# A change to a kernel

A Trainium2 kernel in Tile. Each change is traced through the code before it is run; then its result is given, and at the end why.

## The inputs

From the reference program:

~~~python
D_MODEL = 2048
BATCH = 1
SEQ = 256
DEPTH = 1
A_HEADS = 4
A_DK = 256
A_DV = 512
B_HEADS = 16
B_DK = 128
B_DV = 128
CONV_K = 5
CHUNK = 64
N_BRANCH = 2
D_FF = -(-8 * D_MODEL // (3 * 256)) * 256
EPS = 1e-6
ADA_SCALE = 0.5
A_QK = A_HEADS * A_DK
A_V = A_HEADS * A_DV
B_QKV = 2 * B_HEADS * B_DK + B_HEADS * B_DV
B_V = B_HEADS * B_DV
IN_SIZES = (
    A_QK,
    A_QK,
    A_V,
    A_V,
    2 * A_HEADS,
    2 * A_HEADS,
    B_QKV,
    B_V,
    2 * B_HEADS,
    2 * B_HEADS,
    N_BRANCH * D_MODEL,
)
IN_SPLITS = tuple(int(s) for s in np.cumsum(IN_SIZES)[:-1])
D_IN = int(sum(IN_SIZES))
kernel_name = 'hybrid_mlstm_gdn_bidir_block'
_drawn_inputs = setup_inputs
def setup_inputs(seed: int = 0) -> dict:
    key = jax.random.key(seed)
    ks = jax.random.split(key, 24)
    f32 = jnp.float32
    nrm = lambda k, shape, s: jax.random.normal(k, shape, f32) * s
    gain = lambda k, shape: 1.0 + 0.02 * jax.random.normal(k, shape, f32)
    dt = jnp.exp(jax.random.uniform(ks[10], (DEPTH, 2, B_HEADS), f32, np.log(1e-3), np.log(1e-1)))
    return {
        'x': nrm(ks[0], (BATCH, SEQ, D_MODEL), 1.0),
        'c': nrm(ks[1], (BATCH, D_MODEL), 1.0),
        'ada_w': nrm(ks[2], (DEPTH, D_MODEL, 6 * D_MODEL), ADA_SCALE * D_MODEL ** -0.5),
        'ada_b': nrm(ks[3], (DEPTH, 6 * D_MODEL), 0.02),
        'norm_mix_w': gain(ks[4], (DEPTH, D_MODEL)),
        'w_in': nrm(ks[5], (DEPTH, D_MODEL, D_IN), D_MODEL ** -0.5),
        'mlstm_b_i': nrm(ks[6], (DEPTH, 2, A_HEADS), 0.1),
        'mlstm_b_f': jnp.linspace(3.0, 6.0, A_HEADS, dtype=f32) + nrm(ks[7], (DEPTH, 2, A_HEADS), 0.1),
        'mlstm_norm_w': gain(ks[8], (DEPTH, A_V)),
        'gdn_conv_w': nrm(ks[9], (DEPTH, CONV_K, B_QKV), CONV_K ** -0.5),
        'gdn_A_log': jnp.log(jax.random.uniform(ks[11], (DEPTH, 2, B_HEADS), f32, 1.0, 16.0)),
        'gdn_dt_bias': dt + jnp.log(-jnp.expm1(-dt)),
        'gdn_norm_w': gain(ks[12], (DEPTH, B_V)),
        'w_branch_a': nrm(ks[13], (DEPTH, A_V, D_MODEL), A_V ** -0.5),
        'w_branch_b': nrm(ks[14], (DEPTH, B_V, D_MODEL), B_V ** -0.5),
        'w_out': nrm(ks[15], (DEPTH, D_MODEL, D_MODEL), D_MODEL ** -0.5),
        'norm_ffn_w': gain(ks[16], (DEPTH, D_MODEL)),
        'w_gate_up': nrm(ks[17], (DEPTH, D_MODEL, 2 * D_FF), D_MODEL ** -0.5),
        'w_down': nrm(ks[18], (DEPTH, D_FF, D_MODEL), D_FF ** -0.5),
        'norm_final_w': gain(ks[19], (D_MODEL,)),
    }
def setup_inputs(seed=0):
    import zlib
    import numpy as np
    out = dict(_drawn_inputs(seed))
    spreads = {}
    factors = {'norm_mix_w': 8.0,
     'mlstm_b_i': 8.0,
     'mlstm_norm_w': 8.0,
     'gdn_A_log': 3.093,
     'gdn_norm_w': 8.0,
     'norm_ffn_w': 8.0,
     'norm_final_w': 2.913}
    for name, (base, spread) in spreads.items():
        noise = np.random.default_rng([zlib.crc32(name.encode()), seed]).standard_normal(out[name].shape)
        drawn = base * np.exp(spread * noise) if base else spread * noise
        out[name] = __import__('jax').numpy.asarray(drawn.astype(out[name].dtype))
    for name, factor in factors.items():
        out[name] = (out[name] * factor).astype(out[name].dtype)
    return out
~~~

## The kernel

This version passes the check below. Parts that the changes do not touch are left out, as marked.

~~~python
from contextlib import ExitStack
import numpy as np
import concourse.bass as bass
import concourse.tile as tile
from concourse import mybir
from concourse._compat import with_exitstack
F32 = mybir.dt.float32
F32R = mybir.dt.float32r
AF = mybir.ActivationFunctionType
ALU = mybir.AluOpType
PSUM = bass.MemoryType.PSUM
P = 128
T = 256
D = 2048
KB = D // P
EPS = 1e-6
NH_A, DK_A, DV_A = 4, 256, 512
NH_B, DK_B = 16, 128
FF = 5632
FB = FF // P
KD = 11
GRP = 4
N0 = 4 + 3 * GRP
PK_ADAB = 0
PK_NMIX = 96
PK_NFFN = 112
PK_MNW = 128
PK_GNW = 144
PK_CONV = 160
PK_GB = 400
PK_ALOG = 401
PK_N = 402
CS_D = 0
CS_ID = 128
CS_SGN = 384
CS_OWN = 385
CS_NEXT = 389
CS_HALF = 393
CS_EVEN = 395
CS_ODD = 396
CS_N = 397
@with_exitstack
def hybrid_block(ctx: ExitStack, tc: tile.TileContext, xr, nfr, crow, pk_d, cst_d, ada2, ada4, win0, winb, wint, wba, wbb, wo, wgu, wd, out, dbg=None):
    nc = tc.nc
    V, S, G, PE = nc.vector, nc.scalar, nc.gpsimd, nc.tensor
    def pool(stack, name, bufs=1, **kw):
        return stack.enter_context(tc.tile_pool(name=name, bufs=bufs, **kw))
    cp = pool(ctx, "cp")
    st = pool(ctx, "st")
# ... lines 50 to 53 left out
    crp = pool(ctx, "crp")
    bigA = pool(sa, "bigA", 2, side="right")
    def big(p, dt, name):
        return p.tile([P, KB, T], dt, tag="b16", name=name)
    def order(ins, yes=True):
        return tc.keep_in_program_order(ins) if yes else ins
    def gps(name):
        return g_ps.tile([P, 512], F32, tag="g", name=name)
    row_c = crp.tile([P, D + 2], F32, name="crow")
    pk = cp.tile([P, PK_N], F32, name="pk")
    cst = cp.tile([P, CS_N], F32, name="cst")
    cp.tile([P, 20], F32, name="edge")
    c1 = st.tile([1, D], F32, tag="raw", bufs=3, name="c1")
    S.dma_start(c1, crow.unsqueeze(0))
    S.dma_start(cst[:, CS_ID : CS_ID + P], cst_d[:, CS_ID : CS_ID + P])
    pkn = cp.tile([P, KB], F32, name="pkn")
    S.dma_start(pkn, pk_d[:, PK_NMIX : PK_NFFN])
    S.dma_start(cst[:, CS_SGN:], cst_d[:, CS_SGN:])
    ident = cst[:, CS_ID : CS_ID + P]
    sgn = cst[:, CS_SGN : CS_SGN + 1]
    ones = cp.tile([P, P], F32, name="ones")
    V.memset(ones, 1.0)
    ones1 = ones[:, 0:1]
    onesr = cp.tile([P, P], F32R, name="onesr")
    V.tensor_copy(onesr, ones)
    mods = cp.tile([P, 2, 2, KB], F32R, name="mods")
    epsc = cp.tile([P, 1], F32, name="epsc")
    V.memset(epsc, EPS)
    mod = cp.tile([P, 64], F32, name="mod")
    V.memset(row_c[:, D:], 1.0)
    def c_row(g):
        pc_ = acc_ps.tile([P, 512], F32, tag="acc", name=f"crow{g}")
        order(PE.matmul(pc_, ones[0:1], c1[:, g * 512 : (g + 1) * 512], start=True, stop=True))
        order(S.activation(row_c[:, g * 512 : (g + 1) * 512], pc_, AF.Silu))
    asked, unasked, homes = [], [], [rows_p]
    def ask():
        part, b = unasked.pop(0)
        home = homes.pop(0)
        raw = home.tile([P, D], F32, tag="ada", name=f"ada{part}_{b}")
        order(nc.sync.dma_start(raw, ada4[part - 2, b]))
        asked.append([part, b, raw, home, 0])
    def add():
        part, b, raw, home, _ = asked.pop(0)
        homes.append(home)
        c = (part - 2) * KB + b
        order(V.scalar_tensor_tensor(raw, raw, 1.0, row_c[:, :D], ALU.mult, ALU.mult, accum_out=mod[:, c : c + 1]))
        if b == KB - 1:
            c, o = slice((part - 2) * KB, (part - 1) * KB), PK_ADAB + part * KB
            V.tensor_tensor(mod[:, c], mod[:, c], pk[:, o : o + KB], ALU.add)
    def ada_parts(*parts):
        unasked.extend((part, b) for part in parts for b in range(KB))
    def raw_tile(shape, name):
        return st.tile(shape, F32, tag="raw", bufs=3, name=name)
    behind = []
    def settle(keep=0, only=None):
        now = [f for f in behind if only is None or f.__name__ == only]
        for f in now[: len(now) - keep]:
            behind.remove(f)
            f()
    count, every = [0], [0]
    owed, held = [0], [False]
    beside = [False]
    def sums(n=1):
        while n and (unasked or asked):
            if not asked:
                ask()
            add()
            n -= 1
    def pump():
        count[0] += 1
        for a in asked:
            a[-1] += 1
        if every[0] and count[0] % every[0] == 0:
            owed[0] = 1
        more = bool(unasked and every[0] and homes)
        if asked and owed[0] and asked[0][-1] > 2 and not held[0]:
            owed[0] = 0
            add()
        if more:
            ask()
    def fjob(name, src, done):
        ps = acc_ps.tile([P, 512], F32, tag="acc", name=f"acc_{name}")
# ... lines 136 to 138 left out
        for k0 in range(0, KB, 8):
            wh = st.tile([P, 8, P], F32R, tag="wh", bufs=3, name=f"wh_{name}_{k0}")
            wl = st.tile([P, 8, P], F32R, tag="wl", bufs=3, name=f"wl_{name}_{k0}")
            S.activation(wh, raw[:, k0 : k0 + 8], AF.Copy)
            settle()
            order(V.tensor_tensor(wl, raw[:, k0 : k0 + 8], wh.bitcast(F32), ALU.subtract), beside[0])
            for k in range(8):
                kk = k0 + k
                PE.matmul(o, wh[:, k], woven(hh[:, kk]), start=kk == 0, stop=False)
                PE.matmul(o, wh[:, k], woven(hl[:, kk]), start=False, stop=False)
                PE.matmul(o, wl[:, k], woven(hh[:, kk]), start=False, stop=kk == KB - 1)
            pump()
            if k0:
                done(o.rearrange("p (c h) -> p h c", h=2))
            yield True
    def woven(a, n=2):
        return a.rearrange("p (h c) -> p c h", h=n)
    def tjob(name, chunks, xh, xl, done, early=0, by_token=None, steps=1, parts=((0, slice(0, 512)), (1, slice(0, 512)))):
        raws = {}
        def halves(u, k0):
            if u not in raws:
                raws[u] = raw_tile([P, 4, 512], f"raw_{name}_{u}")
                nc.sync.dma_start(raws[u], chunks[u])
            wh = st.tile([P, 2, 512], F32R, tag="wh", bufs=3, name=f"wh_{name}_{u}_{k0}")
            wl = st.tile([P, 2, 512], F32R, tag="wl", bufs=3, name=f"wl_{name}_{u}_{k0}")
            order(S.activation(wh, raws[u][:, k0 : k0 + 2], AF.Copy), early)
            settle()
            order(V.tensor_tensor(wl, raws[u][:, k0 : k0 + 2], wh.bitcast(F32), ALU.subtract), early or beside[0])
            return wh, wl
        todo = [(u, k0) for u in range(len(chunks)) for k0 in (0, 2)]
        made = []
        for i, q in enumerate(todo[:early]):
            made.append(halves(*q))
            if steps > 1 or i == early - 1:
                yield True
        ps = [acc_ps.tile([P, 512], F32, tag="acc", name=f"acc_{name}_{t}") for t in range(2)]
        last = 4 * len(chunks) - 1
        if by_token:
            todo = todo[:-2]
        for n, (u, k0) in enumerate(todo):
            wh, wl = made.pop(0) if made else halves(u, k0)
            for k in range(2):
                kk = 4 * u + k0 + k
                for t in range(2):
                    c = slice(t * P, (t + 1) * P)
                    order(PE.matmul(ps[t], xh[:, kk, c], woven(wh[:, k]), start=kk == 0, stop=False), early and steps > 1)
                    PE.matmul(ps[t], xl[:, kk, c], woven(wh[:, k]), start=False, stop=False)
                    PE.matmul(ps[t], xh[:, kk, c], woven(wl[:, k]), start=False, stop=kk == last)
            pump()
            if k0:
                if u == len(chunks) - 1:
                    done(ps)
            yield True
            if early and steps > 1:
                if n + early < len(todo):
                    made.append(halves(*todo[n + early]))
                yield True
        if by_token:
            w = [halves(len(chunks) - 1, k0) for k0 in (0, 2)]
            by_token()
            for i, (t, part) in enumerate(parts):
                if i > 1:
                    ps.append(acc_ps.tile([P, 512], F32, tag="acc", name=f"acc_{name}_{i}"))
                c = slice(t * P, (t + 1) * P)
                o = ps[i][:, : part.stop - part.start]
                for k in range(4):
                    kk = last - 3 + k
                    wh, wl = (woven(a[:, k % 2])[:, part.start // 2 : part.stop // 2] for a in w[k // 2])
                    PE.matmul(o, xh[:, kk, c], wh, start=i == 2 and not k, stop=False)
                    PE.matmul(o, xl[:, kk, c], wh, start=False, stop=False)
                    PE.matmul(o, xh[:, kk, c], wl, start=False, stop=kk == last)
                done(t, ps[i], part)
                yield True
    def run(job):
        for _ in job:
            pass
    fills = []
    def fill(n=1):
        while n and fills:
            if next(fills[0], None):
                n -= 1
            else:
                fills.pop(0)
    def split(hi, lo, v):
        S.activation(hi, v, AF.Copy)
        V.tensor_tensor(lo, v, hi.bitcast(F32), ALU.subtract)
    bT = cp.tile([P, 2, 32], F32, name="bT")
    eT = cp.tile([P, 2, 2, 8], F32, name="eT")
    mT = cp.tile([P, 2, 2, 8], F32, name="mT")
# ... lines 228 to 238 left out
    hl = big(bigA, F32R, "hl")
    evp = pool(sa, "evp", side="right")
    fr = pool(sf, "fr", side="right")
    Dm = cst[:, CS_D : CS_D + 384]
    heads, parts = {}, {}
    npad = [0]
    NB = 6
    NP_ = 4
    pads = []
    for i in range(NP_):
        pd = fr.tile([P, T + 4], F32, name=f"pad{i}")
        G.memset(pd, 0.0)
        pads.append(pd)
    als = {}
    def decay_load(h):
        al = als[h] = fr.tile([P, 2, T + 8], F32, tag="al", bufs=2, name=f"al{h}")
        order(G.memset(al[:, :, 0:8], 0.0))
        order(G.dma_start(al[:, :, 8:], alpha_d[:, h].partition_broadcast(P)))
    def gdn_conv(h, j, ps, pin=False):
        if j == 0:
            kq = fr.tile([P, 2, T], F32, tag="kq", bufs=2, name=f"kq{h}")
            vf = fr.tile([P, T], F32, tag="vf", bufs=2, name=f"vf{h}")
            parts[h] = (kq, vf)
            if h == 1:
                decay_load(h)
        kq, vf = parts[h]
        cb = (16 + h, h, 32 + h)[j]
        w = [pk[:, PK_CONV + 5 * cb + i : PK_CONV + 5 * cb + i + 1] for i in range(5)]
        pd = pads[npad[0] % NP_]
        npad[0] += 1
        if ps is not None:
            S.activation(pd[:, 2 : T + 2].rearrange("p (h c) -> p h c", h=2), ps, AF.Copy)
        settle(1)
        cv = fr.tile([P, T], F32, tag="cv", bufs=2, name=f"cv{h}_{j}")
        S.activation(cv, pd[:, 2 : T + 2], AF.Copy, scale=w[2])
        for i in (0, 1, 3, 4):
            order(V.scalar_tensor_tensor(cv, pd[:, i : i + T], w[i], cv, ALU.mult, ALU.add), pin)
        def end():
            order(S.activation(kq[:, j] if j < 2 else vf, cv, AF.Silu))
            if ps is None:
                evict(3 * h + j + 1 + NP_)
        behind.append(end)
    szs = {}
    def keep(dst, fn, name):
        def done(ps):
            ev = evp.tile([P, 2, 512], F32, tag="ev", bufs=1, name=f"ev_{name}")
            for t in range(2):
                S.activation(ev[:, t], ps[t], fn)
            S.dma_start(dst, ev)
        return done
    def keep_f(dst, name):
        def done(ps):
            ev = evp.tile([P, T], F32, tag="evf", bufs=2, name=f"ev_{name}")
            S.activation(ev.rearrange("p (h c) -> p h c", h=2), ps, AF.Copy)
            S.dma_start(dst, ev)
        return done
    def z_job(g, early=0):
        def done(ps):
            szs[g] = evp.tile([P, 2, 512], F32, tag="sz", bufs=1, name=f"sz{g}")
            for t in range(2):
                S.activation(szs[g][:, t], ps[t], AF.Silu)
        return tjob(f"z{g}", [wint[g, u] for u in range(4)], hh, hl, done, early)
    def b_job(h, j):
        return fjob(f"b{h}_{j}", winb[3 * (h - GRP) + j], lambda ps: gdn_conv(h, j, ps))
    def a_qk(h, j):
        return fjob(f"a{h}_{j}", winb[36 + 4 * h + j], keep_f(kq_d[h][j], f"a{h}_{j}"))
    def a_vo(i, h):
        return tjob(
            f"{'vo'[i]}{h}", [wint[4 + 4 * i + h, u] for u in range(4)], hh, hl,
            keep((v_d, o_d)[i][h], (AF.Copy, AF.Sigmoid)[i], f"{'vo'[i]}{h}"),
        )
    def m_job(i, g):
        return tjob(
            f"m{'ab'[i]}{g}", [wint[12 + 4 * i + g, u] for u in range(4)], hh, hl,
            keep((ma_d, mb_d)[i][g], AF.Sigmoid, f"m{'ab'[i]}{g}"),
        )
# ... lines 315 to 317 left out
    def evict(o):
        if o <= 3 * GRP:
            S.activation(pads[(o - 1) % NP_][:, 2 : T + 2], first[o], AF.Copy)
    def gates(w0, zz, first):
# ... lines 322 to 325 left out
        u = w0.tile([P, T], F32, name="u")
        order(S.activation(u, zz, AF.Abs))
        order(S.activation(u, u, AF.Exp, scale=-1.0))
        gdn_conv(0, 0, None, True)
        yield
        ea = w0.tile([P, 1], F32, name="ea")
        order(S.activation(ea, pk[:, PK_ALOG : PK_ALOG + 1], AF.Exp))
        den = w0.tile([P, T], F32, name="gden")
# ... lines 334 to 336 left out
        tr = w0.tile([P, 2, T], F32, name="tr")
# ... lines 338 to 344 left out
        s2 = w0.tile([P, T], F32, name="s2")
        V.tensor_tensor(s2, u, u, ALU.mult)
        poly = w0.tile([P, T], F32, name="poly")
# ... lines 348 to 356 left out
        sp = w0.tile([P, T], F32, name="sp")
        V.scalar_tensor_tensor(sp, zz, 0.0, poly, ALU.max, ALU.add)
        V.tensor_scalar(sp, sp, ea, -1.0, ALU.mult, ALU.mult)
        def factors():
            order(S.activation(s2[32:64], sp[32:64], AF.Exp))
            G.dma_start(alpha_d.rearrange("d h t -> (d h) t"), s2[32:64])
            decay_load(0)
# ... lines 364 to 367 left out
        mm = w0.tile([P, 2, T + 1], F32, name="mm")
        G.memset(mm[64:72], 0.0)
        R = slice(64, 72)
        V.tensor_tensor_scan(mm[R, 0, 1:], fi[R], zz[R], 0.0, ALU.add, ALU.max)
        V.tensor_tensor_scan(mm[R, 1, 0:T][:, ::-1], fi[R, ::-1], zz[R, ::-1], 0.0, ALU.add, ALU.max)
        ex = w0.tile([P, 2, 3, T], F32, name="ex")
# ... lines 374 to 379 left out
        def weights():
            order(S.activation(ex[R], ex[R], AF.Exp))
            for v in range(2):
                r0 = 64 + 4 * v
                G.dma_start(mal_d[v], ex[r0 : r0 + 4, v, 0])
# ... lines 385 to 389 left out
        ev0 = w0.tile([P, D + 2], F32, tag="ra", bufs=5, name="ev0")
# ... lines 391 to 406 left out
    with ExitStack() as s0:
        w0 = pool(s0, "w0")
        x = w0.tile([P, KB, T], F32, name="x")
        ss = w0.tile([P, 2], F32, name="ssx")
        rows = w0.tile([P, T], F32, name="rows")
        xt = []
        for t in range(2):
            xt.append(w0.tile([P, D + 2], F32, tag="ra", bufs=5, name=f"xt{t}"))
# ... lines 415 to 421 left out
        order(S.activation(ss, ss, AF.Sqrt, bias=epsc, scale=1.0 / D))
        def spans(b):
            return (slice(0, 1024), slice(1024, D + 2)) if b == KB - 1 else (slice(0, D + 2),)
        def loads(b):
            ra = [w0.tile([P, D + 2], F32, tag="ra", bufs=5, name=f"ra{b}_{i}") for i in range(2)]
            raw = st.tile([P, N0, P], F32, tag="raw", bufs=3, name=f"raw0_{b}")
            for i in range(2):
                for c in spans(b):
                    order(nc.sync.dma_start(ra[i][:, c], ada2[b, :, i, c]))
            n = 4 if b == KB - 1 else N0
            for o in range(0, N0, n):
                order(nc.sync.dma_start(raw[:, o : o + n], win0[b, :, o : o + n]))
            return ra, raw
        def scale(b, ra):
            m2 = w0.tile([P, 2, 2], F32, tag="m2", bufs=3, name=f"m2_{b}")
            summed(b, ra[0], pkn[:, b : b + 1], m2[:, 0])
            return m2
        def summed(b, rows, f, m):
            cs = spans(b)
            for i, c in enumerate(cs):
                order(V.scalar_tensor_tensor(rows[:, c], rows[:, c], f, row_c[:, c], ALU.mult, ALU.mult, accum_out=m[:, i : i + 1]))
            if len(cs) > 1:
                order(V.tensor_tensor(m[:, 0:1], m[:, 0:1], m[:, 1:2], ALU.add))
        def spread(b):
            order(V.tensor_tensor(x[:, b], x[:, b], rows, ALU.mult))
# ... lines 447 to 449 left out
        dg = w0.tile([P, T], F32, name="dgx")
# ... lines 451 to 459 left out
        prow = acc_ps.tile([P, 512], F32, tag="acc", name="prow")
        order(PE.matmul(prow[:, :T], ones, dg, start=True, stop=True))
        order(S.activation(rows, prow[:, :T], AF.Copy))
        order(S.activation(w0.tile([P, 1], F32, name="warm"), ones1, AF.Exp))
        banks = [acc_ps.tile([P, 512], F32, tag="acc", name=f"first{i}") for i in range(4)]
        banks += [gps(f"first{i}") for i in range(4, 8)]
        first = [banks[o // 2][:, (o % 2) * T : (o % 2 + 1) * T] for o in range(N0)]
        def constants():
            for c in (slice(0, CS_ID), slice(CS_ID + P, CS_SGN)):
                nc.sync.dma_start(cst[:, c], cst_d[:, c])
# ... lines 470 to 488 left out
        wh = [st.tile([P, 8, P], F32R, tag="wh", bufs=3, name=f"wh_first{i}") for i in range(2)]
        wl = [st.tile([P, 8, P], F32R, tag="wl", bufs=3, name=f"wl_first{i}") for i in range(2)]
# ... lines 491 to 499 left out
        zz = w0.tile([P, T], F32, name="zz")
# ... lines 501 to 508 left out
        for i, _ in enumerate(opened):
# ... lines 510 to 514 left out
    ccs = [bk.tile([P, 2, 2, P], F32, name=f"cc{i}") for i in range(NB)]
    R = bk.tile([P, 2, 8, 32], F32, name="R")
    X = bk.tile([P, 2, 8, 2, 32], F32, name="X")
    UL = bk.tile([P, 2, 8, P], F32, name="UL")
# ... lines 519 to 521 left out
    def gdn_phase1(h):
# ... lines 523 to 525 left out
        dec = fr.tile([P, 2, 384], F32, tag="dec", bufs=1, name=f"dec{h}")
        def decay():
            af, ab = al[:, 0, 8:], al[:, 1, 8:]
            for o, a, m in (
                (dec[:, 0, 0:256], af, Dm[:, 128:384]),
                (dec[:, 0, 256:384], af[:, P:], ident),
                (dec[:, 1, 0:256][:, ::-1], ab[:, ::-1], Dm[:, 0:256][:, ::-1]),
                (dec[:, 1, 256:384][:, ::-1], ab[:, 0:P][:, ::-1], ident[:, ::-1]),
            ):
                order(V.tensor_tensor_scan(o, a, m, 0.0, ALU.mult, ALU.add), not h)
        if h >= 2:
            decay()
        kh = fr.tile([P, 2, T], F32R, tag="kqh", bufs=1, name=f"kqh{h}")
        kl = fr.tile([P, 2, T], F32R, tag="kql", bufs=1, name=f"kql{h}")
        S.activation(kh, kq, AF.Copy)
        V.tensor_tensor(kl, kq, kh.bitcast(F32), ALU.subtract)
        sq = fr.tile([P, 2, T], F32, tag="sqkq", bufs=1, name=f"sqkq{h}")
# ... lines 543 to 554 left out
        sm = bk.tile([P, 12], F32, tag="sm", bufs=NB + 1, name=f"sm{h}")
        r4, sig, nsg = sm[:, 0:4], sm[:, 4:8], sm[:, 8:12]
        nn = fr.tile([P, 8], F32, tag="nn", bufs=2, name=f"nn{h}")
# ... lines 558 to 565 left out
        vv = bk.tile([P, 2, P], F32, tag="vv", bufs=NB, name=f"vv{h}")
        for t in range(2):
            S.activation(vv[:, t], vps[:, t * P : (t + 1) * P], AF.Copy, scale=nn[:, t : t + 1])
        mi = fr.tile([P, 4, P], F32, tag="mi", bufs=1, name=f"mi{h}")
        mb = fr.tile([P, 2, P], F32, tag="mb", bufs=1, name=f"mb{h}")
        gg = bk.tile([P, 2, P], F32, tag="gg", bufs=NB, name=f"gg{h}")
        at = bk.tile([P, 2, 384], F32, tag="at", bufs=NB, name=f"at{h}")
# ... lines 573 to 595 left out
        if g not in uus:
            uus[g] = bk.tile([64, 32, 32], F32, tag="uu", bufs=1, name=f"uu{g}")
# ... lines 598 to 609 left out
        def corners():
            for b in range(4):
                r0, c0 = 32 * b, 32 * (b ^ 1)
                order(S.activation(cc[r0 : r0 + 32, 0, :, c0 : c0 + 32], (mb if b % 2 else mi)[r0 : r0 + 32, 0:2, c0 : c0 + 32], AF.Copy))
            for b in range(2):
                r0, c0 = 64 * b, 64 * (b ^ 1)
                order(S.activation(cc[r0 : r0 + 64, 1, :, c0 : c0 + 64], (mb if b else mi)[r0 : r0 + 64, 0:2, c0 : c0 + 64], AF.Copy))
# ... lines 617 to 619 left out
    def gdn_invert(g):
        uu = uus.pop(g)
        tmp = bk.tile([64, 256], F32, tag="utmp", bufs=1, name=f"utmp{g}")
        def store(rows):
            G.dma_start(inv_d[g][:, rows], uu[:, rows])
# ... lines 625 to 644 left out
    def gdn_blocks(g):
        cg = bk.tile([P, 2, 512], F32, tag="uu", bufs=1, name=f"cg{g}")
# ... lines 647 to 651 left out
        def mix(dst, a, ca, b, cb):
            order(V.tensor_scalar(dst, b, cb, None, ALU.mult))
            order(V.scalar_tensor_tensor(dst, a, ca, dst, ALU.mult, ALU.add))
# ... lines 655 to 670 left out
    def gdn_phase2(g, p):
# ... lines 672 to 678 left out
        pt0 = bk.tile([P, 4, P], F32, tag="pt", bufs=2, name=f"pt0_{g}_{p}")
# ... lines 680 to 690 left out
        E_ = p2[:, 0:P]
        Et = bk.tile([P, P], F32, tag="Et", bufs=1, name=f"Et{g}_{p}")
# ... lines 693 to 699 left out
        pt1 = bk.tile([P, 4, P], F32, tag="pt", bufs=2, name=f"pt1_{g}_{p}")
# ... lines 701 to 717 left out
        z = bk.tile([P, 2, 4, P], F32, tag="z", bufs=1, name=f"z{g}_{p}")
        r = bk.tile([P, 2, 2, P], F32, tag="r", bufs=1, name=f"r{g}_{p}")
        pair4 = lambda ps: ps.rearrange("p (e k c) -> p e k c", e=2, k=2)
        def apply(name, rhs, t0, t1):
            ps = pair4(gps(f"{name}_{g}_{p}"))
            for e in range(2):
                PE.matmul(ps[:, e, 0], UL4[:, 0, t0, 2 * p + e], rhs(e)[:, 0], start=True, stop=True)
                PE.matmul(ps[:, e, 1], UL4[:, 1, t1, 2 * p + e], rhs(e)[:, 1], start=True, stop=True)
            for e in range(2):
                sg3 = hd[e][5]
                S.activation(z[:, e, t0], ps[:, e, 0], AF.Copy, scale=sg3[:, t0, 0:1])
                S.activation(z[:, e, 2 + t1], ps[:, e, 1], AF.Copy, scale=sg3[:, t1, 1:2])
# ... lines 730 to 740 left out
        px = gps(f"px_{g}_{p}")
# ... lines 742 to 757 left out
        for e in range(2):
            h, hl_ = 4 * g + 2 * p + e, 2 * p + e
            obt = obp.tile([P, T], F32, tag="obt", bufs=2, name=f"obt{h}")
# ... lines 761 to 763 left out
    def gdn_norm(g, p, po2, rqs):
        ons = [bk.tile([P, 2, P], F32, tag="on", bufs=2, name=f"on{g}_{p}_{e}") for e in range(2)]
        so = bk.tile([P, 3, 2, 2], F32, tag="so", bufs=2, name=f"so{g}_{p}")
# ... lines 767 to 772 left out
        sz = szs[g]
        def scaled():
            order(S.activation(so[:, 1], so[:, 1], AF.Sqrt, bias=epsc, scale=1.0 / (DK_B * DK_B)))
            V.reciprocal(so[:, 1], so[:, 1])
            for e in range(2):
                V.scalar_tensor_tensor(so[:, 2, e], rqs[e], DK_B**-0.5, so[:, 1, e], ALU.mult, ALU.mult)
            for e, t in te:
                c = (2 * p + e) * P
                V.scalar_tensor_tensor(
                    ons[e][:, t], po2[:, (2 * e + t) * P : (2 * e + t + 1) * P], so[:, 2, e, t : t + 1], sz[:, t, c : c + P], ALU.mult, ALU.mult
                )
        behind.append(scaled)
        return ons
    def steps(*gens):
        gens = list(gens)
        while gens:
            gens = [g for g in gens if next(g, "end") != "end"]
            if gens:
                yield
    def drive(gen, n=2):
        for _ in gen:
            fill(n)
    def stream(h0):
        todo = []
        def piece():
            for q in list(todo):
                q[0] -= 1
                if not q[0]:
                    todo.remove(q)
                    next(heads1[q[1]])
# ... lines 803 to 816 left out
    def o_load(g, home):
        o4 = home.tile([P, 4, T], F32, tag="o4", bufs=2 if g else 1, name=f"o4_{g}")
        G.dma_start(o4, ob_d[g].rearrange("h p t -> p h t"))
        return o4
    def mlstm(h):
        mp, load = mq["pool"], G
        bc = mp.tile([P, 2, T], F32, tag="bc", bufs=2, name=f"bc{h}")
        for d in range(2):
            order(load.dma_start(bc[:, d], mal_d[d, h].partition_broadcast(P)), h < 2)
        kq = mp.tile([P, 4, T], F32, tag="mkq", bufs=3, name=f"mkq{h}")
        order(load.dma_start(kq, kq_d[h].rearrange("j p t -> p j t")), h < 2)
        yield
        dec = mp.tile([P, 2, 384], F32, tag="mdec", bufs=2, name=f"mdec{h}")
# ... lines 830 to 846 left out
        vt = mp.tile([P, 2, DV_A], F32, tag="mkq", bufs=3, name=f"vt{h}")
# ... lines 848 to 855 left out
        so = ml.tile([P, 2, DV_A], F32, tag="so", bufs=2, name=f"sgo{h}")
# ... lines 857 to 867 left out
        dn = ml.tile([P, 2, 2], F32, tag="dn", bufs=2, name=f"dn{h}")
# ... lines 869 to 872 left out
        hs = ml.tile([P, 2, DV_A], F32, tag="hs", bufs=2, name=f"hs{h}")
        sq = ml.tile([P, DV_A], F32, tag="sqh", bufs=2, name=f"sqh{h}")
        ss = ml.tile([P, 2], F32, tag="ssh", bufs=2, name=f"ssh{h}")
# ... lines 876 to 888 left out
        S.activation(ss, ss, AF.Sqrt, bias=epsc, scale=1.0 / DV_A)
# ... lines 890 to 906 left out
    after = (0, 1, 2, 1, 2, 2, 2, 2, 4, 0)
    last = (0, 1, 2, 1, 2, 2, 1, 1, 3, 0)
    second = (0, 2, 2, 1, 2, 2, 2, 2, 3, 0)
    for pair in ((0, 1), (2, 3)):
# ... lines 911 to 915 left out
        for n, _ in enumerate(steps(*(heads1[h] for h in pair))):
            fill(3 + n)
    ada_parts(2, 3, 4)
    def invert(g):
        gen = gdn_invert(g)
        next(gen)
        fill(4 if g else 6)
        beside[0] = g > 0
        for _ in gen:
            fill(1)
        beside[0] = False
# ... lines 927 to 969 left out
    pool(sc, "edgeC").tile([P, 56], F32, name="edgeC")
# ... lines 971 to 974 left out
    def o_split(g, o4):
        order(S.activation(obh[:, 4 * g : 4 * g + 4], o4, AF.Copy))
        order(V.tensor_tensor(obl[:, 4 * g : 4 * g + 4], o4, obh[:, 4 * g : 4 * g + 4].bitcast(F32), ALU.subtract))
    def y_b(g):
        gt = gtp.tile([P, 2, 512], F32, tag="gt", bufs=2, name=f"gtb{g}")
        def done(ps):
            for t in range(2):
                V.tensor_tensor(mg[:, t, g * 512 : (g + 1) * 512], gt[:, t], ps[t], ALU.mult)
        for n, x in enumerate(by(g, done)):
            if n == 2:
                order(nc.sync.dma_start(gt, mb_d[g]))
            yield x
    def by(g, done):
        return tjob(f"yb{g}", [wbb[g, u] for u in range(4)], obh, obl, done)
    def y_a(g):
        gt = gtp.tile([P, 2, 512], F32, tag="gt", bufs=2, name=f"gta{g}")
        nc.sync.dma_start(gt, ma_d[g])
        def done(ps):
            c = slice(g * 512, (g + 1) * 512)
            for t in range(2):
                V.tensor_tensor(gt[:, t], gt[:, t], ps[t], ALU.mult)
                V.tensor_tensor(mg[:, t, c], mg[:, t, c], gt[:, t], ALU.add)
        return tjob(f"ya{g}", [wba[g, u] for u in range(4)], hah, hal, done)
    def merged(g, mgh, mgl):
        for e2 in range(2):
            px = gps(f"pxm{g}_{e2}")
            for e in range(2):
                f = 2 * e2 + e
                for t in range(2):
                    PE.transpose(
                        px[:, e * T + t * P : e * T + (t + 1) * P], mg[:, t, g * 512 + f * P : g * 512 + (f + 1) * P], ident
                    )
            b = 4 * g + 2 * e2
            split(mgh[:, b : b + 2], mgl[:, b : b + 2], px.rearrange("p (e t) -> p e t", e=2))
    def y_bs():
        for g in range(4):
            yield from y_b(g)
    o4s.append(o_load(1, ml))
    every[0] = owed[0] = 0
    held[0] = False
    cores = steps(*first2)
    fill(1)
    next(cores)
    fill(2)
    next(cores)
    for g in range(2):
        o_split(g, o4s[g])
        o4s.append(o_load(g + 2, ml))
        if not g:
            next(cores)
    o_split(2, o4s[2])
    fill(1000)
    sq_.close()
    sa.close()
    sd = ExitStack()
    pool(sd, "edgeD", side="right").tile([P, 48], F32, name="edgeD")
    bigD = pool(sd, "bigD", 2, side="right")
    mgp = pool(sd, "mgp", side="right")
    hah, hal = big(bigD, F32R, "hah"), big(bigD, F32R, "hal")
    mg = mgp.tile([P, 2, D], F32, name="mg")
# ... lines 1035 to 1040 left out
    every[0] = 1
    drive(steps(mlstm(2), mlstm(3)), 3)
    fill(1000)
    mgh, mgl = big(bigC, F32R, "mgh"), big(bigC, F32R, "mgl")
    sm_.close()
    sr_ = ExitStack()
    sr = pool(sr_, "sr")
    homes.append(sr)
    every[0] = 3
    gm = sr.tile([P, D], F32, name="gm")
    dgs = {}
    def row_diag(part, g, rp):
        ms = mods[:, part == 5]
        if not g:
            m = mod[:, (part - 2) * KB : (part - 1) * KB]
            V.tensor_copy(ms[:, 0], m)
            V.tensor_tensor(ms[:, 1], m, ms[:, 0].bitcast(F32), ALU.subtract)
        dg = dgs[part, g] = rp.tile([P, 2, 4, P], F32R, tag="dg", bufs=2, name=f"dg{part}_{g}")
        for i in range(2):
            V.tensor_tensor(
                dg[:, i], ident.unsqueeze(1).broadcast_to([P, 4, P]),
                ms[:, i, 4 * g : 4 * g + 4].bitcast(F32).unsqueeze(2).broadcast_to([P, 4, P]), ALU.mult,
            )
    def row_spread(part, g, dst):
        pr = gps(f"row{part}_{g}")
        dg = dgs.pop((part, g)).rearrange("p i e c -> p i (e c)")
        for i in range(2):
            PE.matmul(pr, onesr, woven(dg[:, i]), start=i == 0, stop=i == 1)
        S.activation(woven(dst[:, g * 512 : (g + 1) * 512]), pr.rearrange("p (c h) -> p c h", h=2), AF.Copy)
    for g in range(4):
        for i, _ in enumerate(y_a(g)):
            if g and i == 3:
                merged(g - 1, mgh, mgl)
            if i in (1, 5) and g < 2:
                row_diag(2, 2 * g + i // 4, sr)
            if i in (3, 7) and g < 2:
                row_spread(2, 2 * g + i // 4, gm)
    def o_job(g, front=None):
        return tjob(f"o{g}", [wo[g, u] for u in range(4)], mgh, mgl, lambda *a: done_o(g, *a), by_token=front,
                    parts=((0, slice(0, 512)), (1, slice(0, 256)), (1, slice(256, 512))))
    o_first = o_job(0)
    for _ in range(2):
        next(o_first)
    merged(3, mgh, mgl)
    sw = ExitStack()
    sd.close()
    xp = pool(ctx, "xp", side="right")
    wp = pool(sw, "wp")
    x1 = xp.tile([P, 2, D], F32, name="x1")
    S.dma_start(x1, xr)
    def residual(t, g, ps, gate, ss, rp, hold=False, part=slice(0, 512), acc=None, new=slice(0, 512), between=None):
        c = slice(g * 512 + part.start, g * 512 + part.stop)
        n = slice(g * 512 + new.start, g * 512 + new.stop)
        tm = rp.tile([P, 512], F32, tag="tm", bufs=2, name=f"tm{ss.name}_{t}_{g}_{part.start}")
        order(V.tensor_tensor(tm[:, part], ps[:, : part.stop - part.start], gate[:, c], ALU.mult), hold)
        if between:
            between()
        order(V.tensor_tensor(x1[:, t, c], x1[:, t, c], tm[:, part], ALU.add), hold)
        order(S.activation(tm[:, new], x1[:, t, n], AF.Square, accum_out=ss[:, t, g : g + 1] if acc is None else acc), hold)
    def root():
        order(S.activation(rs1[:, 2:3], ones1, AF.Sqrt))
    def means(ss, rs):
        order(V.tensor_reduce(rs[:, 3:5], ss[:, :, 0:3], mybir.AxisListType.X, ALU.add))
        order(V.tensor_scalar(rs[:, 3:5], rs[:, 3:5], 1.0 / D, EPS, ALU.mult, ALU.add))
    def token_root(rs, t, part=None):
        order(S.activation(rs[:, t : t + 1], rs[:, part or 5 + t :][:, :1], AF.Sqrt, bias=rs[:, 3 + t : 4 + t], scale=1.0 / D))
    def token_rstd(rs, t):
        order(V.reciprocal(rs[:, t : t + 1], rs[:, t : t + 1]))
    ss1 = xp.tile([P, 2, 4], F32, name="ss1")
    rs1 = xp.tile([P, 8], F32, name="rs1")
    sgs, later, xns, hfs = {}, {}, {}, {}
    class Late:
        def __init__(self, key):
            self.key = key
        def __getitem__(self, i):
            return later[self.key][i]
    def gate_done(j):
        def done(ps):
            sgs[j] = later["pool"].tile([P, 2, 512], F32, tag="sg", bufs=2, name=f"sg{j}")
            for t in range(2):
                S.activation(sgs[j][:, t], ps[t], AF.Silu)
        return done
    def gate(j):
        return tjob(f"gt{j}", [wgu[j, 0, u] for u in range(4)], Late("h"), Late("l"), gate_done(j), 0 if j else 2, steps=2)
    gt0 = gate(0)
    affn = xp.tile([P, KB], F32, name="affn")
    sh = ExitStack()
    hp = pool(sh, "hp", side="right")
    def normed(q, t, parts, eng):
        if q not in xns:
            xns[q] = hp.tile([P, 2, 512], F32, tag="sg", bufs=2, name=f"xn{q}")
        o, i = xns[q][:, t, parts], x1[:, t, q * 512 + parts.start : q * 512 + parts.stop]
        if eng is G:
            G.tensor_scalar(o, i, ss1[:, t, 3:4], None, ALU.mult)
        elif eng is V:
            order(V.tensor_scalar(o, i, rs1[:, t : t + 1], None, ALU.mult))
        else:
            order(S.activation(o, i, AF.Copy, scale=rs1[:, t : t + 1]))
    left, right = slice(0, 256), slice(256, 512)
    def last_o(t, ps, part):
        sq = rs1[:, 5 + t : 6 + t]
        if not t:
            residual(0, 3, ps, gm, ss1, wp, True, acc=sq)
            token_root(rs1, 0)
        elif part == left:
            residual(1, 3, ps, gm, ss1, wp, True, acc=sq, new=left)
        else:
            def first_tile():
                order(V.scalar_tensor_tensor(rs1[:, 4:5], sq, 1.0 / D, rs1[:, 4:5], ALU.mult, ALU.add))
                token_rstd(rs1, 0)
                normed(0, 0, left, S)
            residual(1, 3, ps, gm, ss1, wp, True, part, rs1[:, 7:8], part, first_tile)
            token_root(rs1, 1, 7)
            token_rstd(rs1, 1)
    def front_o():
        next(gt0)
        means(ss1, rs1)
    def done_o(g, *a):
        if g == 3:
            last_o(*a)
        else:
            for t, ps in enumerate(a[0]):
                residual(t, g, ps, gm, ss1, wp)
    for g in range(4):
        if g == 3:
            root()
        for i, _ in enumerate(o_job(g, front_o if g == 3 else None) if g else o_first, 0 if g else 2):
            if g == 3 and i == 3:
                every[0] = owed[0] = 0
                sums(P)
                homes.remove(sr)
                V.scalar_tensor_tensor(
                    affn, mod[:, 2 * KB : 3 * KB], 1.0, pk[:, PK_NFFN : PK_NFFN + KB], ALU.add, ALU.mult
                )
    if dbg is not None and "x1" in dbg:
        G.dma_start(dbg["x1"], x1)
    ada_parts(5)
    sw.close()
    sr_.close()
    sc.close()
    pool(ctx, "edgeF").tile([P, 56], F32, name="edgeF")
    fp = pool(ctx, "fp")
    hfh = hp.tile([P, KB, T], F32R, name="hfh")
    hfl = hp.tile([P, KB, T], F32R, name="hfl")
    later.update(pool=hp, h=hfh, l=hfl)
    ffh = fp.tile([P, FB, T], F32R, name="ffh")
    ffl = fp.tile([P, FB, T], F32R, name="ffl")
    def block(b):
        px = gps(f"pxn{b}")
        for t in range(2):
            f = b % 4 * P
            order(PE.transpose(px[:, t * P : (t + 1) * P], xns[b // 4][:, t, f : f + P], ident))
        hfs[b] = hp.tile([P, T], F32, tag="hf", bufs=2, name=f"hf{b}")
        f, m = affn[:, b : b + 1], mod[:, KB + b : KB + b + 1]
        def scaled():
            if b % 2 and b > 2:
                order(S.activation(hfs[b], px[:, 0:T], AF.Identity, scale=f, bias=m))
            else:
                order(V.tensor_scalar(hfs[b], px[:, 0:T], f, m, ALU.mult, ALU.add))
        def high():
            if b % 2 and b > 2:
                order(S.activation(hfh[:, b], hfs[b], AF.Copy))
            else:
                order(S.activation(hfh[:, b], px[:, 0:T], AF.Identity, scale=f, bias=m))
        return scaled, high
    def low(b):
        order(V.tensor_tensor(hfl[:, b], hfs.pop(b), hfh[:, b].bitcast(F32), ALU.subtract))
    def pair(b, split):
        (s0, h0), (s1, h1) = block(b), block(b + 1)
        s0()
        split()
        h0()
        s1()
        h1()
        low(b)
        low(b + 1)
    normed(0, 1, left, V)
    for t in range(2):
        normed(0, t, right, S)
    order(S.activation(ss1[:, :, 3], rs1[:, 0:2], AF.Copy))
    for b in range(2):
        scaled, high = block(b)
        scaled()
        high()
    low(0)
    low(1)
    pair(2, lambda: next(gt0))
    for t in range(2):
        normed(1, t, slice(0, 512), G)
    for b in range(2, KB, 2):
        next(gt0)
        if b + 2 < KB:
            pair(b + 2, lambda: next(gt0))
        else:
            next(gt0)
        if b % 4 == 0 and b < 12:
            for t in range(2):
                normed(b // 4 + 1, t, slice(0, 512), G)
    next(gt0)
    every[0] = 8
    for j in range(FB // 4):
        run(gate(j) if j else gt0)
        sg = sgs.pop(j)
        run(tjob(f"up{j}", [wgu[j, 1, u] for u in range(4)], hfh, hfl,
                 lambda ps: [V.tensor_tensor(sg[:, t], sg[:, t], ps[t], ALU.mult) for t in range(2)]))
        for e2 in range(2):
            px = gps(f"pxf{j}_{e2}")
            for e in range(2):
                f = 2 * e2 + e
                for t in range(2):
                    PE.transpose(px[:, e * T + t * P : e * T + (t + 1) * P], sg[:, t, f * P : (f + 1) * P], ident)
            b = 4 * j + 2 * e2
            split(ffh[:, b : b + 2], ffl[:, b : b + 2], px.rearrange("p (e t) -> p e t", e=2))
    sh.close()
    dp = pool(ctx, "dp", side="right")
    gf = dp.tile([P, D], F32, name="gf")
    nf = dp.tile([P, D], F32, name="nf")
# ... lines 1258 to 1262 left out
    ss2 = xp.tile([P, 2, 4], F32, name="ss2")
    rs2 = xp.tile([P, 8], F32, name="rs2")
    def finish(t):
        token_root(rs2, t)
        token_rstd(rs2, t)
        r = rs2[:, t : t + 1]
        for g in (2, 0, 3, 1):
# ... lines 1270 to 1274 left out
            else:
                order(S.activation(o, o, AF.Copy, scale=r))
        for g in (2, 0, 3, 1):
            c = slice(g * 512, (g + 1) * 512)
            order((S if t and g == 1 else nc.sync).dma_start(out[:, t, c], x1[:, t, c]))
    def front_d():
        means(ss2, rs2)
        root()
    for g in range(4):
        c = slice(g * 512, (g + 1) * 512)
        def done_d(*a, g=g):
            if g == 3:
                residual(a[0], g, a[1], gf, ss2, dp, True, acc=rs2[:, 5 + a[0] : 6 + a[0]])
                finish(a[0])
            else:
                for t, ps in enumerate(a[0]):
                    residual(t, g, ps, gf, ss2, dp)
        run(tjob(f"d{g}", [wd[g, u] for u in range(KD)], ffh, ffl, done_d, by_token=front_d if g == 3 else None))
        if g < 3:
            for t in range(2):
                V.tensor_tensor(x1[:, t, c], x1[:, t, c], nf[:, c], ALU.mult)
def _blocks(w, nb, kb=KB):
    k, n = w.shape
    return np.ascontiguousarray(w.reshape(kb, P, nb, P).transpose(2, 1, 0, 3))
def _woven(w, n=2):
    return np.ascontiguousarray(w.reshape(*w.shape[:-1], -1, n).swapaxes(-1, -2)).reshape(w.shape)
def _groups(w):
    k, n = w.shape
    return _woven(w.reshape(k // 512, 4, P, n // 512, 512).transpose(3, 0, 2, 1, 4))
def _fm(v):
    return v.reshape(-1, P).T
def _arrays(x, c, ada_w, ada_b, norm_mix_w, w_in, mlstm_b_i, mlstm_b_f, mlstm_norm_w, gdn_conv_w,
# ... lines 1307 to 1330 left out
    w = w_in[0]
    col = lambda o, n=P: np.arange(o, o + n)
    parts = []
    for h in range(NH_B):
        for s in (1, 0, 2):
            parts.append(col(6160 + s * 2048 + h * P))
    for h in range(NH_A):
        parts += [col(1024 + h * 256, 256), col(h * 256, 256)]
    gate = np.zeros((D, P), np.float32)
    gate[:, 0:32] = w[:, 14352:14384]
    gate[:, 32:64] = w[:, 14384:14416]
    gate[:, 64:72] = w[:, 6144:6152]
# ... lines 1343 to 1347 left out
    bias = np.zeros((2, KB, P, 2), np.float32)
# ... lines 1349 to 1364 left out
        "wo": _groups(w_out[0]),
# ... lines 1366 to 1368 left out
def kernel(**inputs):
# ... lines 1370 to 1373 left out
    args = [
        nc.dram_tensor(name, a.shape, mybir.dt.from_np(a.dtype), kind="ExternalInput").ap() for name, a in arrays.items()
    ]
    args.append(nc.dram_tensor("outT", (P, 2, D), F32, kind="ExternalOutput").ap())
# ... lines 1378 to 1383 left out
~~~

## The check

Each version is built for the chip and then run in the instruction-level simulator with its race detector on. The run must end, and the outputs must be finite and agree with the reference within bounds. A version can fail by a data race, a semaphore race, a deadlock, NaN or inf, wrong values, a read of memory that it has not written, or a refusal by the build. The simulator fills memory that was never written with NaN and refuses most reads of bytes that still belong to an earlier tile. Tile gives a tile its slot at its first write; tiles of one tag take their slots in the order in which the code first writes them, while other ready work may be reordered; a deadlock over slots is found when the kernel is built.

## Change 1, to the kernel above

~~~diff
--- before.py
+++ after.py
@@ -153,14 +153,15 @@
             yield True
     def woven(a, n=2):
         return a.rearrange("p (h c) -> p c h", h=n)
-    def tjob(name, chunks, xh, xl, done, early=0, by_token=None, steps=1, parts=((0, slice(0, 512)), (1, slice(0, 512)))):
+    def tjob(name, chunks, xh, xl, done, early=0, by_token=None, steps=1, late=2, lead=None, parts=((0, slice(0, 512)), (1, slice(0, 512)))):
         raws = {}
         def halves(u, k0):
             if u not in raws:
                 raws[u] = raw_tile([P, 4, 512], f"raw_{name}_{u}")
                 nc.sync.dma_start(raws[u], chunks[u])
-            wh = st.tile([P, 2, 512], F32R, tag="wh", bufs=3, name=f"wh_{name}_{u}_{k0}")
-            wl = st.tile([P, 2, 512], F32R, tag="wl", bufs=3, name=f"wl_{name}_{u}_{k0}")
+            home = lead if lead and not u else st
+            wh = home.tile([P, 2, 512], F32R, tag="wh", bufs=2 if home is lead else 3, name=f"wh_{name}_{u}_{k0}")
+            wl = home.tile([P, 2, 512], F32R, tag="wl", bufs=2 if home is lead else 3, name=f"wl_{name}_{u}_{k0}")
             order(S.activation(wh, raws[u][:, k0 : k0 + 2], AF.Copy), early)
             settle()
             order(V.tensor_tensor(wl, raws[u][:, k0 : k0 + 2], wh.bitcast(F32), ALU.subtract), early or beside[0])
@@ -174,7 +175,20 @@
         ps = [acc_ps.tile([P, 512], F32, tag="acc", name=f"acc_{name}_{t}") for t in range(2)]
         last = 4 * len(chunks) - 1
         if by_token:
-            todo = todo[:-2]
+            ends, todo = todo[-late:], todo[:-late]
+        if lead:
+            for t in range(2):
+                for k in range(4):
+                    hi, lo = (woven(a[:, k % 2]) for a in made[k // 2])
+                    c = slice(t * P, (t + 1) * P)
+                    for a, w in ((xh, hi), (xh, lo), (xl, hi)):
+                        order(PE.matmul(ps[t], a[:, k, c], w, start=not k and w is hi and a is xh, stop=False))
+                    if k % 2:
+                        yield True
+                        if t:
+                            made.append(halves(*todo[k // 2 + 2]))
+                            yield True
+            todo, made = todo[2:], made[2:]
         for n, (u, k0) in enumerate(todo):
             wh, wl = made.pop(0) if made else halves(u, k0)
             for k in range(2):
@@ -194,15 +208,15 @@
                     made.append(halves(*todo[n + early]))
                 yield True
         if by_token:
-            w = [halves(len(chunks) - 1, k0) for k0 in (0, 2)]
+            w = [halves(*q) for q in ends]
             by_token()
             for i, (t, part) in enumerate(parts):
                 if i > 1:
                     ps.append(acc_ps.tile([P, 512], F32, tag="acc", name=f"acc_{name}_{i}"))
                 c = slice(t * P, (t + 1) * P)
                 o = ps[i][:, : part.stop - part.start]
-                for k in range(4):
-                    kk = last - 3 + k
+                for k in range(2 * late):
+                    kk = last + 1 - 2 * late + k
                     wh, wl = (woven(a[:, k % 2])[:, part.start // 2 : part.stop // 2] for a in w[k // 2])
                     PE.matmul(o, xh[:, kk, c], wh, start=i == 2 and not k, stop=False)
                     PE.matmul(o, xl[:, kk, c], wh, start=False, stop=False)
@@ -1076,7 +1090,7 @@
             if i in (3, 7) and g < 2:
                 row_spread(2, 2 * g + i // 4, gm)
     def o_job(g, front=None):
-        return tjob(f"o{g}", [wo[g, u] for u in range(4)], mgh, mgl, lambda *a: done_o(g, *a), by_token=front,
+        return tjob(f"o{g}", [wo[g, u] for u in range(4)], mgh, mgl, lambda *a: done_o(g, *a), by_token=front, late=3,
                     parts=((0, slice(0, 512)), (1, slice(0, 256)), (1, slice(256, 512))))
     o_first = o_job(0)
     for _ in range(2):
@@ -1121,11 +1135,17 @@
                 S.activation(sgs[j][:, t], ps[t], AF.Silu)
         return done
     def gate(j):
-        return tjob(f"gt{j}", [wgu[j, 0, u] for u in range(4)], Late("h"), Late("l"), gate_done(j), 0 if j else 2, steps=2)
-    gt0 = gate(0)
+        return tjob(f"gt{j}", [wgu[j, 0, u] for u in range(4)], Late("h"), Late("l"), gate_done(j), 0 if j else 2, steps=2, lead=None if j else xq)
     affn = xp.tile([P, KB], F32, name="affn")
     sh = ExitStack()
     hp = pool(sh, "hp", side="right")
+    hfh = hp.tile([P, KB, T], F32R, name="hfh")
+    hfl = hp.tile([P, KB, T], F32R, name="hfl")
+    later.update(pool=hp, h=hfh, l=hfl)
+    sl = ExitStack()
+    xq = pool(sl, "xq", side="right")
+    gt0 = gate(0)
+    scaling = {}
     def normed(q, t, parts, eng):
         if q not in xns:
             xns[q] = hp.tile([P, 2, 512], F32, tag="sg", bufs=2, name=f"xn{q}")
@@ -1136,24 +1156,57 @@
             order(V.tensor_scalar(o, i, rs1[:, t : t + 1], None, ALU.mult))
         else:
             order(S.activation(o, i, AF.Copy, scale=rs1[:, t : t + 1]))
-    left, right = slice(0, 256), slice(256, 512)
+    left, right, whole = slice(0, 256), slice(256, 512), slice(0, 512)
+    def turned(t):
+        px = gps(f"pxn_{t}")
+        for b in range(4):
+            order(PE.transpose(px[:, b * P : (b + 1) * P], xns[0][:, t, b * P : (b + 1) * P], ident))
+        scaling[t] = px, xq.tile([P, 4, P], F32, tag="hf4", bufs=1, name=f"hf4_{t}")
+    def factors_of(b):
+        return affn[:, b : b + 1], mod[:, KB + b : KB + b + 1]
+    def high1(t, b):
+        f, m = factors_of(b)
+        order(S.activation(hfh[:, b, t * P : (t + 1) * P], scaling[t][0][:, b * P : (b + 1) * P], AF.Identity, scale=f, bias=m))
+    def low1(t, b):
+        f, m = factors_of(b)
+        px, hf = scaling[t]
+        c = slice(t * P, (t + 1) * P)
+        order(V.tensor_scalar(hf[:, b], px[:, b * P : (b + 1) * P], f, m, ALU.mult, ALU.add))
+        order(V.tensor_tensor(hfl[:, b, c], hf[:, b], hfh[:, b, c].bitcast(F32), ALU.subtract))
+    def share(t):
+        order(S.activation(ss1[:, t, 3:4], rs1[:, t : t + 1], AF.Copy))
+        normed(1, t, whole, G)
     def last_o(t, ps, part):
         sq = rs1[:, 5 + t : 6 + t]
         if not t:
             residual(0, 3, ps, gm, ss1, wp, True, acc=sq)
             token_root(rs1, 0)
         elif part == left:
-            residual(1, 3, ps, gm, ss1, wp, True, acc=sq, new=left)
+            def first_tile():
+                token_rstd(rs1, 0)
+                normed(0, 0, right, V)
+                normed(0, 0, left, S)
+            residual(1, 3, ps, gm, ss1, wp, True, acc=sq, new=left, between=first_tile)
+            share(0)
         else:
-            def first_tile():
+            turned(0)
+            def first_block():
+                high1(0, 0)
+                low1(0, 0)
                 order(V.scalar_tensor_tensor(rs1[:, 4:5], sq, 1.0 / D, rs1[:, 4:5], ALU.mult, ALU.add))
-                token_rstd(rs1, 0)
-                normed(0, 0, left, S)
-            residual(1, 3, ps, gm, ss1, wp, True, part, rs1[:, 7:8], part, first_tile)
+                high1(0, 1)
+                high1(0, 2)
+            residual(1, 3, ps, gm, ss1, wp, True, part, rs1[:, 7:8], part, first_block)
             token_root(rs1, 1, 7)
+            high1(0, 3)
+            low1(0, 1)
+            low1(0, 2)
             token_rstd(rs1, 1)
+            normed(0, 1, right, V)
+            normed(0, 1, left, S)
+            share(1)
+            low1(0, 3)
     def front_o():
-        next(gt0)
         means(ss1, rs1)
     def done_o(g, *a):
         if g == 3:
@@ -1165,6 +1218,8 @@
         if g == 3:
             root()
         for i, _ in enumerate(o_job(g, front_o if g == 3 else None) if g else o_first, 0 if g else 2):
+            if g == 3 and i in (2, 4):
+                next(gt0)
             if g == 3 and i == 3:
                 every[0] = owed[0] = 0
                 sums(P)
@@ -1178,13 +1233,6 @@
     sw.close()
     sr_.close()
     sc.close()
-    pool(ctx, "edgeF").tile([P, 56], F32, name="edgeF")
-    fp = pool(ctx, "fp")
-    hfh = hp.tile([P, KB, T], F32R, name="hfh")
-    hfl = hp.tile([P, KB, T], F32R, name="hfl")
-    later.update(pool=hp, h=hfh, l=hfl)
-    ffh = fp.tile([P, FB, T], F32R, name="ffh")
-    ffl = fp.tile([P, FB, T], F32R, name="ffl")
     def block(b):
         px = gps(f"pxn{b}")
         for t in range(2):
@@ -1214,20 +1262,19 @@
         h1()
         low(b)
         low(b + 1)
-    normed(0, 1, left, V)
+    next(gt0)
+    next(gt0)
+    turned(1)
+    for b in range(4):
+        high1(1, b)
+        low1(1, b)
+    next(gt0)
+    pair(4, lambda: next(gt0))
+    next(gt0)
+    pair(6, lambda: next(gt0))
     for t in range(2):
-        normed(0, t, right, S)
-    order(S.activation(ss1[:, :, 3], rs1[:, 0:2], AF.Copy))
-    for b in range(2):
-        scaled, high = block(b)
-        scaled()
-        high()
-    low(0)
-    low(1)
-    pair(2, lambda: next(gt0))
-    for t in range(2):
-        normed(1, t, slice(0, 512), G)
-    for b in range(2, KB, 2):
+        normed(2, t, whole, G)
+    for b in range(6, KB, 2):
         next(gt0)
         if b + 2 < KB:
             pair(b + 2, lambda: next(gt0))
@@ -1237,6 +1284,11 @@
             for t in range(2):
                 normed(b // 4 + 1, t, slice(0, 512), G)
     next(gt0)
+    sl.close()
+    pool(ctx, "edgeF").tile([P, 56], F32, name="edgeF")
+    fp = pool(ctx, "fp")
+    ffh = fp.tile([P, FB, T], F32R, name="ffh")
+    ffl = fp.tile([P, FB, T], F32R, name="ffl")
     every[0] = 8
     for j in range(FB // 4):
         run(gate(j) if j else gt0)
~~~

### Trace

1. Hunks in order.
 - `tjob` gains `late`, `lead`. For chunk 0, `halves` may take wh/wl from `lead` (two slots each) instead of `st` (three).
 - `todo` is cut at `-late`. A lead block runs chunk 0 one token tile at a time into `ps[0]`, `ps[1]`.
 - The by-token tail uses `ends` and `2 * late` k values.
 - `o_job` passes `late=3`; `gate(0)` passes `lead=xq`.
 - `hfh`, `hfl`, `later.update` move up; new pool `xq`, closed by `sl`.
 - New helpers `turned`, `high1`, `low1`, `share`; new tag hf4; `last_o` and `front_o` are rewritten.
 - `next(gt0)` moves to i = 2 and 4 of o3. Blocks 0 to 3 leave the `block` route. `fp` opens after `sl.close()`.

2. Indices of the o3 tail. `todo` has 8 entries; `ends` is (2,2),(3,0),(3,2) and five remain, reaching kk 9. In the tail `kk = last + 1 - 2 * late + k` is 16-6+k, so 10 to 15. Entry (2,2) is kk 10, 11 through `w[0]`, and (3,2) is kk 14, 15 through `w[2]`. Every kk occurs once. For d3, `late` is 2 and last is 43: kk 40 to 43, as `last - 3 + k` gave. With `by_token` None, `ends` is never read.

3. Does the split of token tile 1 still sum up? Part (1,left) finishes `ps[1][:, :256]`; columns 256 to 511 hold kk 0 to 9. `residual(1, 3, ..., new=left)` keeps `part` at 0:512, so those partial columns enter x1. The third part begins a fresh bank with `start=i == 2 and not k` and adds kk 10 to 15 there. The sum is complete, and `Square` with `new=left` counts only finished columns.

4. Slots of st. Three wh and three wl are live in the tail, against bufs=3. The five earlier halves have their matmuls earlier in the code. Could gt0 want a fourth? At i=2 and i=4 it calls `halves(0,0)` and `halves(0,2)`, whose home is `xq`. Its next st pair, `halves(*todo[2])`, comes after the o3 loop. For raw (three slots) the first writes go o3_0, o3_1, gt0_0, o3_2, o3_3: o3_2 needs o3_0, read at i=0 and 1; o3_3 needs o3_1, read at i=2 and 3. gt0_0 stays until i=4. No write needs a slot whose last reader comes later in the code, so no cycle here.

5. The lead block by hand. `made` has q0, q1. For t=0, k=0..3 it uses `made[0]`, `made[0]`, `made[1]`, `made[1]`, yielding after k=1 and 3. For t=1 it also appends `todo[2]`, `todo[3]`, that is (1,0) and (1,2). Then `todo[2:]`, `made[2:]` leave six entries and two made. `start` is true only for k=0 with `xh` and `hi`, the first matmul into each bank. `w is hi` and `a is xh` compare the same objects, since the generator's own `a` does not leak. In the Trainium skill's PSUM page the first matmul of a group clears the bank's bits and the rest accumulate; here `ps[0]` and `ps[1]` are separate banks and later kk start at 4, so no second clear occurs.

6. Is any hfh/hfl block read before it is written? Calls of gt0 in order:
 - N1, N2: halves only, so `Late` is not touched.
 - N3, N4: tile 0, blocks 0 to 3. `last_o` has run `high1(0,0..3)` and `low1(0,0..3)`.
 - N5 after `turned(1)` and all `high1(1,b)`, `low1(1,b)`: tile 1, blocks 0, 1. N6 within `pair(4)`: halves. N7: blocks 2, 3. N8 within `pair(6)`: halves.
 - b=6: N9 reads kk 4, 5, after `pair(4)`; `pair(8)` holds N10. b=8: N11 reads 6, 7. b=10: N13 reads 8, 9. b=12: N15 reads 10, 11. b=14: N17 reads 12, 13; N18 follows; the last `next` is N19, kk 14, 15, after `pair(14)`.
 Each read follows its write, and `run(gt0)` only drains the last yield.

7. xns and tag sg (bufs 2). xns0 is written whole: tile 0 right by V and left by S in `first_tile`, tile 1 likewise in the last branch. `turned(0)` and `turned(1)` follow. xns1 comes from `share(0)`, `share(1)`; `pair(4)` and `pair(6)` read it. `normed(2)` needs xns0's slot, last read by `turned(1)`, earlier. `normed(3)` at b=8 needs xns1's, last read in `pair(6)`. `sgs[0]` is written at N19, after xns2's readers `pair(8)`, `pair(10)`. Free in each case.

8. Statistics. `front_o` still runs `means` before the parts. `token_rstd(rs1, 0)` follows `token_root(rs1, 0)` from the previous part, and both `normed(0,0,...)` follow it. `sq` of tile 1 is added into `rs1[:, 4:5]` in `first_block`, before `token_root(rs1, 1, 7)` uses it as bias. `share(t)` writes `ss1[:, t, 3]` after the reciprocal; `means` reads only columns 0:3. `affn` and mod are written at i=3, the first `high1` after i=6's yield.

9. `turned` fills one g bank: 4×128 fp32 = 2 KiB, exactly a bank. S and V both read it; the skill's PSUM page makes simultaneous reads of one bank by these two an error, but Tile serialises same-bank pairs of different engines. hf4 has one slot: hf4_1 is first written after `low1(0,3)`, hf4_0's last reader. G touches only x1, ss1 and xns, all SBUF.

10. Space while o3 runs, in bytes: st 49152, cp about 5400, row_c 8200, rows_p 8192, obp 2048, two b16 tiles 32768, gt 8192 if still open, edgeC 224, sr 24576, tm 4096, xp about 16600, hp 43008, xq 18432; about 220890. The gate phase, present before the change, holds st, cp, row_c, rows_p, xp, hp, edgeF 224 and fp 90112: about 220890. The new peak is about equal to a sum that already builds. Lines 971-974 are left out, so the first sum is not exact. `sl.close()` precedes `fp`, so xq does not add to that second sum. Right-side closing is xq then hp, last in first out.

11. Names: `xq` is bound before `gate(0)` is called; later j pass None. `whole`, `scaling`, `factors_of` exist before use. No use of ffh precedes its new place.

12. Weighing: nothing found fails. The riskiest access is N3's read of hfh/hfl tile 0 while tile 1 is still unwritten; the slice `c = slice(t * P, (t + 1) * P)` limits it to bytes that `high1(0, b)` and `low1(0, b)` wrote. The residual doubt is space in unseen pools. The forecast is a pass.

Verdict before the run: it passes the check (chance of passing: 82 in 100).

### Result

The version passed the check. It also gave the right result on a Trainium2 chip.

## Why change 1 passed

A near version read memory that it had not written, or went out of bounds:

~~~text
RuntimeError: Attempt to read data for sbuf tensor mod_93 (id: 15) accessed memory that's uninitialized
~~~

From that version to this one:

~~~diff
--- before.py
+++ after.py
@@ -1164,5 +1164,5 @@
         scaling[t] = px, xq.tile([P, 4, P], F32, tag="hf4", bufs=1, name=f"hf4_{t}")
     def factors_of(b):
-        return affn[:, b : b + 1], mod[:, 3 * KB + b : 3 * KB + b + 1]
+        return affn[:, b : b + 1], mod[:, KB + b : KB + b + 1]
     def high1(t, b):
         f, m = factors_of(b)
~~~

The easiest place to break is the index of the shift column in `factors_of`. `mod` has 64 columns, 16 per part: `c = (part - 2) * KB + b`. `mod[:, KB + b : KB + b + 1]` is part 3, columns 16 to 31, the same columns that the unchanged `block` reads. `affn` is built from part 4, columns 32 to 47.

Parts 2, 3 and 4 are queued by `ada_parts(2, 3, 4)`. `sums(P)` at `i == 3` of o3 drains what is left of them, and each part's last `add` also adds the bias. The first `high1(0, 0)` comes later, in the third part of o3's tail, so its columns hold data.

The near version read `3 * KB + b`, which for the blocks 0 to 3 that call `factors_of` is columns 48 to 51; columns 48 to 63 belong to part 5. `ada_parts(5)` is called only after the o3 loop, and those rows are first added under `every[0] = 8` in the gate phase. The index is in bounds, but the bytes were unwritten: the message names `mod_93` as "uninitialized". It names no instruction; the reader is likely the first `high1(0, 0)`.

The rule that memory must be written before it is read comes from the check and the message; the column map comes from the code.

The trace in hindsight. The read-order count in step 6 and the timing in step 8 carried the forecast; N1 to N19 and the tail's kk 10 to 15 recount correctly.

Step 8 is false in "`affn` and mod are written at i=3". At i=3 `sums(P)` only finishes parts 2 to 4, columns 0 to 47; columns 48 to 63 are written after `ada_parts(5)`. Part 2 was complete earlier, since `row_diag(2, ...)` reads it.

Step 11 checked that `factors_of` exists, not which columns it reads, and step 12 ranked the `hfh`/`hfl` slice first. So the `mod` index went untested.

Step 10 rested partly on left-out lines; the build settles that space suffices. The build also settles the slot order of step 4.

To carry over. When a change moves or adds a read of a table filled part by part, work out which part the index selects and check that this part, not just the table, is filled before the new first read.
